# A change to a kernel

A Trainium2 kernel in raw Bass. Each change is traced through the code before it is run; then its result is given, and at the end why.

## The inputs

From the reference program:

~~~python
D_MODEL = 1024
BATCH = 1
SEQ = 512
DEPTH = 2
N_META = 16
POOL_WIDTH = D_MODEL // 2
POOL_WINDOWS = (2, 4, 8, 16)
POOL_GROUPS = len(POOL_WINDOWS)
POOL_GROUP_DIM = POOL_WIDTH // POOL_GROUPS
N_HEADS = 8
QK_NOPE_DIM = 64
QK_ROPE_DIM = 32
QK_HEAD_DIM = QK_NOPE_DIM + QK_ROPE_DIM
V_HEAD_DIM = 64
MLA_WIDTH = N_HEADS * V_HEAD_DIM
KV_LORA_RANK = 256
Q_LORA_RANK = 768
ROPE_THETA = 10000.0
NORM_EPS = 1e-6
Q_BLOCK = 128
MASK_VALUE = -1e30
IN_SPLITS = (POOL_WIDTH, POOL_WIDTH, Q_LORA_RANK, KV_LORA_RANK, QK_ROPE_DIM, MLA_WIDTH, D_MODEL, D_MODEL)
D_IN = sum(IN_SPLITS)
IN_SPLIT_POINTS = tuple(int(v) for v in np.cumsum(IN_SPLITS)[:-1])
DEPTH_2 = 1
N_ATTN_HEADS = 8
SUB_HEAD_DIM = 64
V_HEAD_DIM_2 = 2 * SUB_HEAD_DIM
ATTN_WIDTH = N_ATTN_HEADS * V_HEAD_DIM_2
LAMBDA_BASE = 0.8
LAMBDA_AMP = 0.6
LAMBDA_RATE = 0.3
LRU_WIDTH = 1024
LRU_BLOCKS = 8
LRU_BLOCK_DIM = LRU_WIDTH // LRU_BLOCKS
CONV_WIDTH = 4
CONV_PAD_LEFT = (CONV_WIDTH - 1) // 2
LRU_C = 8.0
def setup_inputs(seed=0):
    out = dict(first_inputs(seed))
    for name, value in second_inputs(seed + 1).items():
        if name != "x":
            out[name + "_2"] = value
    return out
def setup_inputs(seed=0):
    import zlib
    import numpy as np
    out = dict(_drawn_inputs(seed))
    spreads = {}
    factors = {'norm_gain': 3.384,
     'pool_scale': 7.432,
     'q_a_norm_gain': 8.0,
     'kv_a_norm_gain': 8.0,
     'q_norm_gain': 8.0,
     'k_norm_gain': 8.0,
     'b_gates_2': 47.126,
     'q_norm_gain_2': 24.272,
     'k_norm_gain_2': 12.934,
     'attn_subln_gain_2': 109.695,
     'lru_ba_2': 200.0,
     'lru_bi_2': 200.0,
     'norm2_gain_2': 9.779,
     'b_group_router_2': 34.634,
     'b_expert_router_2': 44.8,
     'norm1_gain_2': 3.254,
     'lambda_q1_2': 6.163,
     'lambda_k1_2': 5.797,
     'lambda_k2_2': 5.626,
     'conv_w_2': 27.728,
     'conv_b_2': 64.0,
     'lru_wa_2': 45.512,
     'lru_wi_2': 43.408,
     'lru_lambda_2': 41.824,
     'w_lru_o_2': 8.0}
    for name, (base, spread) in spreads.items():
        noise = np.random.default_rng([zlib.crc32(name.encode()), seed]).standard_normal(out[name].shape)
        drawn = base * np.exp(spread * noise) if base else spread * noise
        out[name] = __import__('jax').numpy.asarray(drawn.astype(out[name].dtype))
    for name, factor in factors.items():
        out[name] = (out[name] * factor).astype(out[name].dtype)
    return out
~~~

## The kernel

This version passes the check below. Parts that the changes do not touch are left out, as marked.

~~~python
import math
from contextlib import ExitStack
import numpy as np
import concourse.bass as bass
from concourse import mybir
from concourse.alu_op_type import AluOpType as ALU
F32 = mybir.dt.float32
I32 = mybir.dt.int32
F32R = mybir.dt.float32r
U32 = mybir.dt.uint32
ACT = mybir.ActivationFunctionType
AX = mybir.AxisListType
P = 128
D = 1024
# ... lines 15 to 20 left out
HEADS = 8
SPAN = 32
NOPE, ROPE, VD = 64, 32, 64
QK = NOPE + ROPE
QR, KVR = 768, 256
QC, KC = QR // P, KVR // P
# ... lines 27 to 32 left out
PAD = 16
LV = 22
C_U, C_Z, C_Q, C_ROPE, C_ZM, C_GP, C_GM = 0, 512, 1024, 2048, 2080, 2592, 3616
# ... lines 36 to 41 stand in the diff
SLOT_F = 4096
LOW = 2 * SLOT_F
# ... lines 44 to 48 left out
K_IOTA = K_LT + P
K_TOKEN = K_IOTA + P
K_FIRST = K_TOKEN + 4
K_ONES = K_FIRST + 16
OVER = 7
K_NTH = K_ONES + 48
K_OE = K_NTH + OVER
K_OT = K_OE + 48
K_END = K_OT + 48
S = SEQ
QT = S // P
# ... lines 60 to 62 left out
G2 = 14
DIRS = 2
# ... lines 65 to 70 stand in the diff
def constants():
    t = np.zeros((P, K_END), np.float32)
# ... lines 73 to 105 left out
class Counts:
# ... lines 107 to 111 left out
        self.layer, self.before = None, {}
    def mark(self, sem, label=None, by=1):
        if self.layer == 0:
            self.before.setdefault(sem.name, self.value.get(sem.name, 0))
        self.value[sem.name] = self.value.get(sem.name, 0) + by
        if label is not None:
            assert (sem.name, label, self.layer) not in self.marks, label
            self.marks[sem.name, label, self.layer] = (self.inside and self.inside[0], self.value[sem.name])
# ... lines 120 to 138 left out
    def at(self, sem, label, back=0):
        if self.known is None:
            return 1
        marks = self.known.marks
        if self.layer is not None and back and self.layer == 0:
            return self.known.before[sem.name]
        if self.layer is not None and (sem.name, label, self.layer) in marks:
            return marks[sem.name, label, self.layer - back][1]
        key = (sem.name, label, None)
        loop, v = marks[key if key in marks else (sem.name, label, LAYERS - 1)]
        return self._value(sem.name, loop, v, back)
# ... lines 150 to 158 left out
def program(nc, a, out, known=None, debug=None):
    n = Counts(known)
    mark, at, now = n.mark, n.at, n.now
    with ExitStack() as ctx:
        def sb(name, shape, dt=F32):
            return ctx.enter_context(nc.sbuf_tensor(name, shape, dt))
# ... lines 165 to 168 left out
        def sem(name):
            return ctx.enter_context(nc.semaphore(name))
# ... lines 171 to 183 left out
        trig, trig_split = sb_split("trig", [P, 2, T])
# ... lines 185 to 195 left out
        router = sb("router", [P, DC, GROUPS + EXPERTS])
        router_bias = sb("router_bias", [P, GROUPS + EXPERTS])
        logits = sb("logits", [P, QT, GROUPS + EXPERTS])
# ... lines 199 to 211 stand in the diff
        probs = [flat[:, i * T:(i + 1) * T] for i in range(3)]
        probsT = [flat[:, 3 * T + i * NT * P:3 * T + (i + 1) * NT * P].rearrange("p (j q) -> p j q", j=NT)
# ... lines 214 to 220 left out
        qkf = qk[:, :, :].rearrange("p c t -> p (c t)")
# ... lines 222 to 273 left out
        padf = upad[:, :, :].rearrange("p c t -> p (c t)")
# ... lines 275 to 279 left out
        rope2_a, rope2_b = v[:, 3, :], v[:, 4, :]
# ... lines 281 to 287 stand in the diff
        R_whole = o_split[:, :, :].rearrange("p c t -> p (c t)")
        vtok = v[:, :, :].rearrange("p c t -> p (c t)")
        flat_split = latent_split[:, :, :].rearrange("p c t -> p (c t)")
# ... lines 291 to 293 left out
        x_up = [flat_split[:, 2 * D:3 * D], vflat[:, 0:D]]
        x_low = [flat_split[:, 3 * D:4 * D], vflat[:, D:2 * D]]
        hid = vtok[:, 2 * D:2 * D + HID]
# ... lines 297 to 303 stand in the diff
        raw = [ring[:, i * SLOT_F:(i + 1) * SLOT_F] for i in (2, 0, 1)] + [hres[:, :, :].rearrange("p c t -> p (c t)")[:, 0:SLOT_F],
                                                                              qkf[:, 0:SLOT_F]]
# ... lines 306 to 313 left out
        R = o[:, :, :].rearrange("p c t -> p (c t)")
        acc = ctx.enter_context(nc.psum_tensor("acc", [P, ACCS, 2, 512], F32))
        psum_filled = sem("psum_filled")
        act_evacuated = sem("act_evacuated")
        dve_evacuated = sem("dve_evacuated")
        act_made = sem("act_made")
        dve_made = sem("dve_made")
# ... lines 321 to 334 left out
        stored = sem("stored")
        squared = sem("squared")
# ... lines 337 to 354 stand in the diff
        def tokens_only(label):
# ... lines 356 to 364 left out
        def rows(w, c0, c1):
# ... lines 366 to 392 left out
        def weight(name, of=ring):
            slot, k, m = shapes1[name]
            at_ = slot * (SLOT_F if name[-1] == "+" else SLOT_F // 2)
# ... lines 396 to 418 left out
        for over in ("+",):
# ... lines 420 to 450 left out
        def unit_tiles(u):
            tiles = [k2[:, i, :] for i in range(DC)] + [padf[:, i * S:(i + 1) * S] for i in range(4)]
# ... lines 453 to 467 left out
        def weight_up(jobs_, i):
            _, name, _ = jobs_[i]
            places = places_up(jobs_)
# ... lines 471 to 516 left out
        def _(sp):
# ... lines 518 to 577 left out
            for n.layer in range(LAYERS):
                for i, (name, src) in enumerate(layer_granules(n.layer)):
                    if n.layer or i >= 4:
                        load_granule(i, name, src)
                    if n.layer == LAYERS - 1 and name == "gm2":
# ... lines 583 to 585 left out
                        for x, gains in enumerate(("q_norm_gain_2", "k_norm_gain_2")):
                            sp.dma_start(gain2[:, x, :], a[gains].to_broadcast([P, SUB])).then_inc(const_loaded, 16)
# ... lines 588 to 596 left out
            for name in GRANULES2:
# ... lines 598 to 604 left out
                if name[:3] == "lru":
                    b0 = 4 * int(name[-1])
                    for kind, x in enumerate(("lru_wa_2", "lru_wi_2")):
                        for d in range(DIRS):
                            at_ = 8 * kind + 4 * d
# ... lines 610 to 615 left out
            def expert_weights(expert, over, kinds=("gate", "up", "down")):
                for x in kinds:
                    name = x + over
                    slot = shapes1[name][0]
                    sp.wait_ge(w_free[slot], at(w_free[slot], ("used", name), back=1))
                    sp.sem_inc(held, 1)
# ... lines 622 to 624 left out
            for i, (kind, e) in enumerate(granules):
# ... lines 626 to 635 left out
                elif slot == SLOTS:
                    sp.wait_ge(psum_filled, at(psum_filled, ("x_tok", QT - 1)))
                    sp.wait_ge(dve_made, at(dve_made, ("h3", DC - 1)))
                    sp.wait_ge(x_in[0], 16)
                else:
                    sp.wait_ge(h_stored, 16 * QT)
# ... lines 642 to 647 stand in the diff
            with sp.If(tiles > 0):
                with sp.Fori(0, tiles) as k:
# ... lines 650 to 658 stand in the diff
                sp.dma_start(debug, hres[:, :, :]).then_inc(stored, 16)
                sp.wait_ge(stored, 16 * QT + 16)
        @block.tensor
        def _(pe):
# ... lines 663 to 675 left out
            def done(ins, label):
                ins.then_inc(psum_filled, 1)
                mark(psum_filled, label)
# ... lines 679 to 765 left out
            for n.layer in range(LAYERS):
# ... lines 767 to 786 left out
                def unit(j):
                    kind, i = units[j]
                    t0, nt = TILES[i]
                    first, count, width = (0, QC, HEADS * QK // 2) if kind == "q" else (QC, KC, D // 2)
# ... lines 791 to 793 left out
                    for k in range(count):
# ... lines 795 to 804 left out
                        up, low = cn_up[first + k][:, t0:t0 + nt], cn_low[first + k][:, t0:t0 + nt]
# ... lines 806 to 868 left out
                def back(x):
# ... lines 870 to 1140 left out
            for j in range(2):
                pe.wait_ge(dve_made, at(dve_made, ("pick", j)))
# ... lines 1143 to 1150 left out
            BANK = {"g": acc[:, 0, 0, :], "eu": acc[:, 0, 1, :], "ht": acc[:, 3, 0, :], "pick": acc[:, 3, 1, :]}
# ... lines 1152 to 1170 left out
            def into_hidden(kind, e):
# ... lines 1172 to 1174 left out
                for half in range(2):
                    pe.wait_ge(w_low_made, 2 * i + half + 1)
                    if (kind, e) == ("gate", 0):
                        pe.wait_ge(dve_evacuated, at(dve_evacuated, ("xt_half" if half == 0 else "xt", 0)))
# ... lines 1179 to 1184 left out
                done(ins, (x, e))
            def turn_hidden(tag):
# ... lines 1187 to 1196 stand in the diff
                        c = half * HID // P // 2 + k
                        for side in range(2):
                            n_ = slice(side * 512, side * 512 + 512)
                            ins = three(TWO["y"][:, side, :], hu[:, c, :], hl[:, c, :], wu[:, k, n_], wl[:, k, n_],
# ... lines 1201 to 1207 stand in the diff
            def freed(name):
# ... lines 1209 to 1235 left out
            def hidden_of(e):
                pe.wait_ge(dve_evacuated, at(dve_evacuated, ("eu", e)))
                if e:
                    pe.wait_ge(act_evacuated, at(act_evacuated, ("ht", e - 1)))
                    pe.wait_ge(dve_evacuated, at(dve_evacuated, ("ht", e - 1)))
                turn_hidden(e)
            def down_of(e):
                pe.wait_ge(act_evacuated, at(act_evacuated, ("ht", e)))
# ... lines 1244 to 1250 stand in the diff
            gate_of(0)
            turn_expert(1)
            into_hidden("up", 0)
            for e in range(EXPERTS - 1):
                gate_of(e + 1)
                hidden_of(e)
# ... lines 1257 to 1264 stand in the diff
            tiles = pe.value_load(over_i[0:1, 0:1], min_val=0, max_val=OVER)
            with pe.If(tiles > 0):
                with pe.Fori(0, tiles) as k:
                    n.enter("over", k, 1)
# ... lines 1269 to 1276 stand in the diff
                    pe.wait_ge(act_evacuated, at(act_evacuated, ("xt", "+")))
                    into_hidden_over("g")
                    into_hidden_over("eu")
                    pe.wait_ge(dve_evacuated, at(dve_evacuated, ("eu", "+")))
                    turn_hidden("+")
                    pe.wait_ge(dve_evacuated, at(dve_evacuated, ("ht", "+")))
                    pe.wait_ge(act_evacuated, at(act_evacuated, ("y", "+"), back=1))
# ... lines 1284 to 1286 left out
        def _(act):
# ... lines 1288 to 1304 left out
            def upper(dst, src, label):
                nc.scalar.activation(dst, src, ACT.Copy).then_inc(act_made, 1)
                mark(act_made, label)
            def weights_upper(jobs_, i):
                if i < len(jobs_):
# ... lines 1310 to 1318 left out
                    elif jobs_ is JOBS_A:
                        if n.layer:
                            act.wait_ge(psum_filled, at(psum_filled, ("ym" if i < 2 else "out", DC - 1), back=1))
# ... lines 1322 to 1342 left out
            def h_upper(c, of):
# ... lines 1344 to 1346 left out
                nc.scalar.activation(h_up[c], hres[:, c, :], ACT.Copy, scale=vecs[:, g:g + 1]).then_inc(act_made, 1)
# ... lines 1348 to 1367 left out
            for n.layer in range(LAYERS):
# ... lines 1369 to 1433 left out
                def unit_turned(j):
# ... lines 1435 to 1440 left out
                    nc.scalar.activation((qT if kind == "q" else kT)[0:QK, :, t0:t0 + nt], src, ACT.Copy,
                                         scale=small[0:QK, g:g + 1]).then_inc(act_evacuated, 1)
# ... lines 1443 to 1460 left out
                def back(x):
# ... lines 1462 to 1569 left out
            def evacuated(ins, label):
                ins.then_inc(act_evacuated, 1)
                mark(act_evacuated, label)
            def made(ins, label):
                ins.then_inc(act_made, 1)
                mark(act_made, label)
# ... lines 1576 to 1743 left out
            def weights_up(j):
                if j >= 2 * len(granules):
                    return
                i, half = divmod(j, 2)
# ... lines 1748 to 1750 left out
                    act.wait_ge(dve_made, at(dve_made, ("lru_y", DC - 1)))
# ... lines 1752 to 1758 stand in the diff
                elif j >= UPS and half:
# ... lines 1760 to 1779 left out
            for i in range(QT):
                evacuated(nc.scalar.activation(h_tok[:, i, :].rearrange("t (k p) -> t p k", k=DC),
                                               both(("h_tok", i)).rearrange("t (p k) -> t p k", k=DC), ACT.Copy,
                                               scale=inv_tok[:, i:i + 1]), ("h_tok", i))
            for i in range(QT):
                evacuated(nc.scalar.activation(x_tok[:, i, :], both(("x_tok", i)), ACT.Copy), ("x_tok", i))
                if i == 1:
# ... lines 1787 to 1792 stand in the diff
            def gated(tag):
# ... lines 1794 to 1808 stand in the diff
                    evacuated(nc.scalar.activation(x_up[e][:, 0:HID], acc[:, 1, 0, :], ACT.Copy), ("xt_half", e))
# ... lines 1810 to 1813 left out
                if e >= 2:
                    act.wait_ge(psum_filled, at(psum_filled, ("eu", e - 2)))
                evacuated(nc.scalar.activation(x_up[e % 2], acc[:, 1, :, :].rearrange("p a b -> p (a b)"), ACT.Copy),
                          ("xt", e))
            def expert_gated(e):
                act.wait_ge(psum_filled, at(psum_filled, ("g", e)))
                if e:
                    act.wait_ge(psum_filled, at(psum_filled, ("ht", e - 1)))
# ... lines 1822 to 1836 stand in the diff
                weights_up(j)
            expert_turned(0)
            expert_turned(1)
# ... lines 1840 to 1851 stand in the diff
                    expert_turned(e + 2)
                weights_up(j + 6)
                weights_up(j + 7)
# ... lines 1855 to 1863 stand in the diff
                with act.Fori(0, tiles) as k:
# ... lines 1865 to 1874 stand in the diff
                dve.wait_ge(psum_filled, at(psum_filled, label))
# ... lines 1876 to 1878 left out
            def chain(ins):
                ins.then_inc(dve_step, 1)
                mark(dve_step)
                dve.wait_ge(dve_step, now(dve_step))
            def made(ins, label):
                ins.then_inc(dve_made, 1)
                mark(dve_made, label)
            def evacuated(ins, label):
                ins.then_inc(dve_evacuated, 1)
                mark(dve_evacuated, label)
            stt, ts = nc.vector.scalar_tensor_tensor, nc.vector.tensor_scalar
# ... lines 1890 to 1956 left out
                evacuated(nc.vector.tensor_copy(sin_tok[:, :, half_:], src[:, 1, :, half_:]), "trig")
# ... lines 1958 to 1968 left out
            for n.layer in range(LAYERS):
# ... lines 1970 to 1992 left out
                def halves(x):
# ... lines 1994 to 2034 left out
                def mixed(g):
# ... lines 2036 to 2038 left out
                    first = const[:, K_CNT + g * PAD:K_CNT + (g + 1) * PAD]
# ... lines 2040 to 2105 left out
                def back(x):
# ... lines 2107 to 2410 left out
            def weights_low(j):
                i, half = divmod(j, 2)
                dve.wait_ge(w_up_made, j + 1)
                nc.vector.tensor_tensor(granule_half(i, half, "low"), granule_half(i, half, "raw"),
                                        granule_half(i, half, "up").bitcast(F32), ALU.subtract).then_inc(w_low_made, 1)
# ... lines 2416 to 2426 left out
            def r(at_, *dims):
                x = R[:, at_:at_ + math.prod(dims)]
                return x if len(dims) == 1 else x.rearrange("p (a b) -> p a b", a=dims[0])
            def spread(x, count):
                return x.unsqueeze(2).to_broadcast([P, x.shape[1], count])
# ... lines 2432 to 2444 left out
            other, own = four.unsqueeze(2).to_broadcast(shape), four.unsqueeze(3).to_broadcast(shape)
# ... lines 2446 to 2465 left out
            by_choice = [P, 2, QT, 16]
# ... lines 2467 to 2472 left out
            def pick(dst, place):
                iota = late(K_IOTA, P).unsqueeze(1).to_broadcast([P, QT, P])
                return tt(dst, iota, place.to_broadcast([P, QT, P]), ALU.is_equal)
            for j in range(2):
                made(pick(picks_whole[j], R[:, R_SLOT + 4 * j:R_SLOT + 4 * j + 4].unsqueeze(2)), ("pick", j))
            evacuated(nc.vector.tensor_copy(R[:, R_P:R_P + 80], src[:, 0:80]), "places")
            evacuated(nc.vector.tensor_copy(rows_of[:, 0:EXPERTS], result2("rows_of")[:, 0:EXPERTS]), "rows_of")
            dve.wait_ge(act_made, at(act_made, "shares"))
            chain(tt(R[:, R_X + 16:R_X + 80], R[:, R_X + 16:R_X + 80], R[:, R_R + 16:R_R + 80], ALU.mult))
            chain(nc.vector.tensor_reduce(R[:, R_S:R_S + 20], r(R_X, 20, 4), AX.X, ALU.add))
            chain(nc.vector.reciprocal(R[:, R_S:R_S + 20], R[:, R_S:R_S + 20]))
# ... lines 2484 to 2489 stand in the diff
                if e == 0:
                    for half, label in enumerate(("xt_half", "xt")):
# ... lines 2492 to 2497 left out
                if e >= 2:
                    dve.wait_ge(psum_filled, at(psum_filled, ("eu", e - 2)))
                evacuated(tt(x_low[e % 2], acc[:, 1, :, :].rearrange("p a b -> p (a b)"), x_up[e % 2].bitcast(F32),
                             ALU.subtract), ("xt", e))
            def expert_hidden(e):
                dve.wait_ge(psum_filled, at(psum_filled, ("eu", e)))
                dve.wait_ge(act_evacuated, at(act_evacuated, ("g", e)))
# ... lines 2505 to 2513 stand in the diff
            for e in range(EXPERTS - 1):
# ... lines 2515 to 2520 left out
                expert_hidden(e + 1)
# ... lines 2522 to 2533 stand in the diff
            flags = R[:, R_A:R_A + 48]
            chain(nc.vector.tensor_tensor_scan(R[:, R_A + 48:R_A + 96], late(K_ONES, 48), flags, 0.0,
# ... lines 2536 to 2542 left out
            chain(nc.vector.tensor_reduce(over_t[:, :], lst2, AX.X, ALU.add))
            chain(tt(lst, lst, late(K_OE, 48).unsqueeze(1).to_broadcast(shape), ALU.mult))
# ... lines 2545 to 2575 stand in the diff
                evacuated(tt(hid_by_chunk, hid_by_chunk, acc[:, 0, 1, :].rearrange("s (p k) -> s k p", k=HID // P), ALU.mult), ("eu", tag))
            def hidden_turned(tag):
                dve.wait_ge(psum_filled, at(psum_filled, ("ht", tag)))
                evacuated(nc.vector.tensor_copy(hid_t, acc[:, 3, 0, :].rearrange("p (k s) -> p k s", s=P)),
                          ("ht", tag))
# ... lines 2581 to 2608 stand in the diff
            mark(pool_step)
# ... lines 2610 to 2613 left out
            def chain(ins):
                ins.then_inc(pool_step, 1)
                mark(pool_step)
                pool.wait_ge(pool_step, now(pool_step))
# ... lines 2618 to 2633 left out
            def low_part(dst, src, up, of, label):
                pool.wait_ge(act_made, at(act_made, of))
                nc.gpsimd.tensor_tensor(dst, src, up.bitcast(F32), ALU.subtract).then_inc(pool_made, 1)
# ... lines 2637 to 2641 left out
            for n.layer in range(LAYERS):
                pool.wait_ge(square_sum, at(square_sum, "sum", back=1))
                for c in range(1, QC + KC):
                    first = 0 if c < QC else QC
# ... lines 2646 to 2648 left out
                    if c == first + 1:
                        pool.wait_ge(act_evacuated, at(act_evacuated, ("c", first)))
# ... lines 2651 to 2694 left out
            def weights2_lower(i):
                label, name, j = JOBS_2[i]
                pool.wait_ge(act_made, at(act_made, ("wup",) + label))
                nc.gpsimd.tensor_tensor(columns2(name, j, ring_split), columns2(name, j), weight2_up(i).bitcast(F32),
                                        ALU.subtract).then_inc(pool_made, 1)
# ... lines 2700 to 2719 left out
            for c in range(DC):
                pool.wait_ge(act_evacuated, at(act_evacuated, ("lg", c)))
                nc.gpsimd.tensor_tensor(gelu[c], gelu[c], inv2, ALU.mult).then_inc(pool_made, 1)
# ... lines 2723 to 2731 stand in the diff
                pool.wait_ge(act_made, at(act_made, ("sq2", c)))
# ... lines 2733 to 2738 left out
            pool.wait_ge(dve_evacuated, at(dve_evacuated, "rows_of"))
            for e in range(EXPERTS):
                if e >= 2:
# ... lines 2742 to 2747 stand in the diff
                with pool.Fori(0, tiles) as k:
                    n.enter("over", k, 1)
                    pool.wait_ge(dve_made, at(dve_made, ("rows_of", "+")))
                    pool.sem_inc(held, 1)
# ... lines 2752 to 2765 stand in the diff
       "norm1_gain_2", "w_in_2", "b_gates_2", "q_norm_gain_2", "k_norm_gain_2", "lambda_q1_2", "lambda_k1_2",
# ... lines 2767 to 2787 left out
~~~

## The check

Each version is built for the chip and then run in the instruction-level simulator with its race detector on. The run must end, and the outputs must be finite and agree with the reference within bounds. A version can fail by a data race, a semaphore race, a deadlock, NaN or inf, wrong values, a read of memory that it has not written, or a refusal by the build. The simulator fills memory that was never written with NaN and refuses most reads of bytes that still belong to an earlier tile.

## Change 1, to the kernel above

~~~diff
--- before.py
+++ after.py
@@ -36,6 +36,7 @@
 R_L, R_A, R_B, R_R, R_S, R_X, R_M, R_W, R_P, R_Q, R_WT, R_END = (
     0, 80, 400, 720, 800, 824, 904, 968, 1032, 1112, 1176, 1184)
 R_V = 1200
+R_BY, R_WS, R_TW, R_WP = 1880, 2008, 2024, 2032
 R_KEY, R_TOP, R_SLOT = R_A, R_A + 128, R_A + 132
 R_SEL, R_TO = (R_B, R_B + 64), (R_B + 128, R_B + 192)
 SLOTS = 3
@@ -65,6 +66,8 @@
 TAPS = 4
 GROUPS, EPG = 4, 4
 EXPERTS = GROUPS * EPG
+ADDED = 2
+FETCHED = EXPERTS - ADDED
 HID = 512
 V_N1, V_N2, V_BG, V_SUB, V_CW, V_CB, V_BA, V_BI, V_LM, V_END = (
     0, 8, 16, 32, 33, 65, 73, 89, 105, 121)
@@ -199,13 +202,14 @@
         rt = sb("rt", [P, 1, 8])
         rows_of = sb("rows_of", [P, EXPERTS + 1], U32)
         back_rows = sb("back_rows", [P, 8], U32)
+        added_rows = sb("added_rows", [P, ADDED], U32)
         over_i = sb("over_i", [P, 1 + OVER], I32)
         over_t = sb("over_t", [P, OVER])
         inv = sb("inv", [P, T])
         def late(k, count):
             return rope_w[:, k - K_TIE:k - K_TIE + count]
         h_rows = nc.dram_tensor("h_rows", (S, D), F32, kind="Internal").ap()
-        y_rows = nc.dram_tensor("y_rows", ((EXPERTS + OVER) * P, D), F32, kind="Internal").ap()
+        y_rows = nc.dram_tensor("y_rows", ((FETCHED + 1) * P, D), F32, kind="Internal").ap()
         qT, kT = qk[:, 0:HEADS, :], qk[:, HEADS:, :]
         cq, ckv = latent[:, 0:QC, :], latent[:, QC:, :]
         flat = latent[:, :, :].rearrange("p c t -> p (c t)")
@@ -281,7 +285,6 @@
         PAIRS = 16
         x_tok = workf[:, 0:QT * D].rearrange("p (i d) -> p i d", i=QT)
         h_tok = qkf[:, 0:QT * D].rearrange("p (i d) -> p i d", i=QT)
-        returned = qkf[:, 0:8 * D].rearrange("p (i d) -> p i d", i=8)
         zpf = zp[:, :, :].rearrange("p c t -> p (c t)")
         picks, picks_whole = ([x[:, :, :].rearrange("p c t -> p (c t)")[:, i * 512:(i + 1) * 512]
                                .rearrange("p (i s) -> p i s", i=QT) for i in range(2)] for x in (trig, trig_split))
@@ -297,7 +300,9 @@
         hid_by_chunk, hid_by_run = hid.rearrange("s (k p) -> s k p", p=P), hid.rearrange("s (k p) -> s p k", p=P)
         by_run = lambda x: x.rearrange("s (p k) -> s p k", k=HID // P)
         ht_up, ht_low = kropef_split[:, 0:HID], kropef_split[:, HID:2 * HID]
+        last_up, last_low = flat_split[:, 3 * D:3 * D + HID], flat_split[:, 3 * D + HID:4 * D]
         y_out = gate[:, :, :].rearrange("p c t -> p (c t)")[:, 0:D]
+        y_last = flat[:, 2 * D:3 * D]
         x_exp = flat[:, 2 * D:3 * D].rearrange("p (k s) -> p k s", k=DC)
         hid_t = kropef[:, 0:HID].rearrange("p (k s) -> p k s", k=HID // P)
         RAW, UPS, HALF_W = 5, 6, SLOT_F // 2
@@ -337,18 +342,15 @@
         square_sum = sem("square_sum")
         sum_step = sem("sum_step")
         y_zeroed = sem("y_zeroed")
-        summed = sem("summed")
         raw_loaded = [sem(f"raw_loaded{i}") for i in range(RAW)]
         w_up_made = sem("w_up_made")
         w_low_made = sem("w_low_made")
         first_half = sem("first_half")
         x_in = [sem(f"x_in{i}") for i in range(2)]
-        combined = sem("combined")
         h_stored = sem("h_stored")
         x_gathered = sem("x_gathered")
-        y_stored = sem("y_stored")
         y_main = sem("y_main")
-        all_stored = sem("all_stored")
+        y_added = sem("y_added")
         rows_back = [sem(f"rows_back{i}") for i in range(QT)]
         held = sem("held")
         TOKENS = {"z", "pg", "gp", "yp", "zm", "gm", "ym", "out"}
@@ -642,6 +644,9 @@
                     sp.wait_ge(x_in[0], 16)
                 sp.dma_start(raw[slot], a[f"w_expert_{kind}_2"][0, e].rearrange("(p k) n -> p (k n)", p=P))\
                     .then_inc(raw_loaded[slot], 16)
+            for i in range(QT):
+                sp.wait_ge(rows_back[i], 32)
+                sp.dma_start(out[0, i * P:(i + 1) * P, :], x_tok[:, i, :]).then_inc(stored, 16)
             sp.wait_ge(psum_filled, at(psum_filled, ("y", EXPERTS - 1)))
             sp.wait_ge(dve_made, at(dve_made, "over"))
             tiles = sp.value_load(over_i[0:1, 0:1], min_val=0, max_val=OVER)
@@ -650,9 +655,6 @@
                     n.enter("over", k, 1)
                     expert_weights(sp.value_load(over_i[0:1, bass.ds(k + 1, 1)], min_val=0, max_val=EXPERTS - 1), "+")
                     n.leave()
-            for i in range(QT):
-                sp.wait_ge(combined, i + 1)
-                sp.dma_start(out[0, i * P:(i + 1) * P, :], x_tok[:, i, :]).then_inc(stored, 16)
             sp.wait_ge(stored, 16 * QT)
             if debug is not None:
                 sp.wait_ge(dve_evacuated, at(dve_evacuated, ("out2", DC - 1)))
@@ -1187,10 +1189,11 @@
                 for k in range(HID // P):
                     ins = nc.tensor.transpose(BANK["ht"][:, k * P:(k + 1) * P], hid[:, k * P:(k + 1) * P], ident)
                 done(ins, ("ht", tag))
-            def out_of_hidden(e):
+            def out_of_hidden(e, halves=range(2)):
                 i = granule_no["down", e]
-                hu, hl = (t.rearrange("p (k s) -> p k s", k=HID // P) for t in (ht_up, ht_low))
-                for half in range(2):
+                hu, hl = (t.rearrange("p (k s) -> p k s", k=HID // P)
+                          for t in ((ht_up, ht_low) if e < EXPERTS - 1 else (last_up, last_low)))
+                for half in halves:
                     pe.wait_ge(w_low_made, 2 * i + half + 1)
                     wu, wl = granule_half(i, half, "up"), granule_half(i, half, "low")
                     for k in range(HID // P // 2):
@@ -1201,7 +1204,8 @@
                                         c == 0, c == HID // P - 1)
                     if half == 0:
                         ins.then_inc(first_half, 1)
-                done(ins, ("y", e))
+                if half == 1:
+                    done(ins, ("y", e))
             def weights_of(name):
                 slot = shapes1[name][0]
                 pe.wait_ge(w_loaded[slot], at(w_loaded[slot], name))
@@ -1244,7 +1248,22 @@
                 pe.wait_ge(dve_evacuated, at(dve_evacuated, ("ht", e)))
                 if e:
                     pe.wait_ge(act_evacuated, at(act_evacuated, ("y", e - 1)))
-                out_of_hidden(e)
+                out_of_hidden(e, range(1) if e == EXPERTS - 2 else range(2))
+            def slot_weights():
+                pe.wait_ge(dve_made, at(dve_made, "by_choice"))
+                for j in range(2):
+                    for i in range(QT):
+                        at_ = R_BY + 64 * j + 16 * i
+                        ins = nc.tensor.matmul(BANK["pick"][:, 0:EXPERTS], picks_whole[j][:, i, :].bitcast(F32), R[:, at_:at_ + EXPERTS],
+                                               start=(j == 0 and i == 0), stop=(j == 1 and i == QT - 1))
+                done(ins, "slot_weights")
+            def rows_added():
+                for x in range(ADDED):
+                    pe.wait_ge(dve_made, at(dve_made, ("added_pick", x)))
+                    for i in range(QT):
+                        ins = nc.tensor.matmul(BANK["pick"][:, 32 + x:33 + x], picks[x][:, i, :], late(K_TOKEN + i, 1),
+                                               start=(i == 0), stop=(i == QT - 1))
+                done(ins, "added_rows")
             keep_busy(BANK["pick"], 4, const[:, 0:512])
             turn_expert(0)
             keep_busy(BANK["pick"], 2, const[:, 0:512])
@@ -1257,8 +1276,13 @@
                 into_hidden("up", e + 1)
                 if e + 2 < EXPERTS:
                     turn_expert(e + 2)
+                if e == 0:
+                    slot_weights()
+                if e == 4:
+                    rows_added()
                 down_of(e)
             hidden_of(EXPERTS - 1)
+            out_of_hidden(EXPERTS - 2, range(1, 2))
             down_of(EXPERTS - 1)
             pe.wait_ge(dve_made, at(dve_made, "over"))
             pe.wait_ge(act_evacuated, at(act_evacuated, ("y", EXPERTS - 1)))
@@ -1269,8 +1293,8 @@
                     pe.wait_ge(dve_made, at(dve_made, ("pick", "+")))
                     pe.sem_inc(held, 1)
                     for i in range(QT):
-                        ins = nc.tensor.matmul(BANK["pick"][:, 0:1], picks[0][:, i, :],
-                                               late(K_TOKEN + i, 1), start=(i == 0), stop=(i == QT - 1))
+                        ins = nc.tensor.matmul(BANK["pick"][:, 0:2], picks[0][:, i, :],
+                                               R[:, R_TW + 2 * i:R_TW + 2 * i + 2], start=(i == 0), stop=(i == QT - 1))
                     done(ins, ("pick", "+"))
                     pe.wait_ge(x_gathered, at(x_gathered, ("x", "+")))
                     turn_tokens(("xt", "+"), x_gath[0])
@@ -1752,7 +1776,7 @@
                 elif j == 2:
                     act.wait_ge(psum_filled, at(psum_filled, ("yl", DC - 1)))
                 elif j == 3:
-                    act.wait_ge(y_zeroed, 16 * OVER)
+                    act.wait_ge(y_zeroed, 16)
                 elif j < UPS:
                     act.wait_ge(psum_filled, at(psum_filled, "logits"))
                     act.wait_ge(psum_filled, at(psum_filled, ("h_tok", QT - 1)))
@@ -1787,6 +1811,7 @@
                     act.wait_ge(dve_made, at(dve_made, "shifted"))
                     made(nc.scalar.activation(R[:, R_X:R_X + 80], R[:, R_X:R_X + 80], ACT.Exp), "shares")
             def turned(label):
+                act.wait_ge(y_added, at(y_added, ("y", "+"), back=1))
                 act.wait_ge(psum_filled, at(psum_filled, label))
                 evacuated(nc.scalar.activation(x_exp, acc[:, 1, :, :].rearrange("p a (k s) -> p (a k) s", s=P),
                                                ACT.Copy), label)
@@ -1794,15 +1819,11 @@
                 act.wait_ge(psum_filled, at(psum_filled, ("g", tag)))
                 act.wait_ge(dve_evacuated, at(dve_evacuated, ("ht", tag), back=1))
                 evacuated(nc.scalar.activation(hid_by_run, by_run(acc[:, 0, 0, :]), ACT.Silu), ("g", tag))
-            def results(over, row):
+            def results(over):
                 act.wait_ge(psum_filled, at(psum_filled, ("y", over)))
-                act.wait_ge(y_stored, at(y_stored, ("y", over), back=1))
-                evacuated(nc.scalar.activation(y_out, acc[:, 2, :, :].rearrange("p a b -> p (a b)"), ACT.Copy),
-                          ("y", over))
-                act.wait_ge(act_evacuated, at(act_evacuated, ("y", over)))
-                act.sem_inc(held, 1)
-                act.dma_start(y_rows[bass.ds(row, P), :], y_out).then_inc(y_stored, 16)
-                mark(y_stored, ("y", over), 16)
+                act.wait_ge(dve_made, at(dve_made, ("rows_of", over)))
+                evacuated(nc.scalar.activation(y_out, acc[:, 2, :, :].rearrange("p a b -> p (a b)"), ACT.Copy,
+                                               scale=R[:, R_WP:R_WP + 1]), ("y", over))
             def expert_turned(e):
                 if e == 0:
                     act.wait_ge(psum_filled, at(psum_filled, ("xt_half", e)))
@@ -1822,15 +1843,22 @@
                 evacuated(nc.scalar.activation(hid_by_run, by_run(acc[:, 0, 0, :]), ACT.Silu), ("g", e))
             def hidden_up(e):
                 act.wait_ge(psum_filled, at(psum_filled, ("ht", e)))
-                if e:
+                if e == EXPERTS - 1:
+                    act.wait_ge(psum_filled, at(psum_filled, ("eu", e - 1)))
+                elif e:
                     act.wait_ge(psum_filled, at(psum_filled, ("y", e - 1)))
-                evacuated(nc.scalar.activation(ht_up, acc[:, 3, 0, :], ACT.Copy), ("ht", e))
+                evacuated(nc.scalar.activation(ht_up if e < EXPERTS - 1 else last_up, acc[:, 3, 0, :], ACT.Copy), ("ht", e))
             def expert_out(e):
                 act.wait_ge(psum_filled, at(psum_filled, ("y", e)))
-                if e:
+                if e == 0:
+                    act.wait_ge(dve_made, at(dve_made, "slot_weights"))
+                elif e <= FETCHED:
                     act.wait_ge(y_main, 16 * e)
-                evacuated(nc.scalar.activation(y_out, acc[:, 2, :, :].rearrange("p a b -> p (a b)"), ACT.Copy),
-                          ("y", e))
+                evacuated(nc.scalar.activation(y_out if e < EXPERTS - 1 else y_last,
+                                               acc[:, 2, :, :].rearrange("p a b -> p (a b)"), ACT.Copy,
+                                               scale=R[:, R_WS + e:R_WS + e + 1]), ("y", e))
+                if e >= FETCHED:
+                    return
                 act.wait_ge(act_evacuated, at(act_evacuated, ("y", e)))
                 act.dma_start(y_rows[e * P:(e + 1) * P, :], y_out).then_inc(y_main, 16)
             for j in range(EARLY_SPLITS, UPS):
@@ -1840,12 +1868,14 @@
             expert_gated(0)
             for e in range(EXPERTS - 1):
                 j = 2 * granule_no["gate", e + 1]
+                if e == FETCHED:
+                    expert_out(e - 1)
                 weights_up(j + 2)
                 weights_up(j + 3)
                 weights_up(j + 4)
                 expert_gated(e + 1)
                 hidden_up(e)
-                if e:
+                if e and e < FETCHED:
                     expert_out(e - 1)
                 weights_up(j + 5)
                 if e + 2 < EXPERTS:
@@ -1855,9 +1885,6 @@
             hidden_up(EXPERTS - 1)
             expert_out(EXPERTS - 2)
             expert_out(EXPERTS - 1)
-            act.sem_inc(y_stored, 1)
-            mark(y_stored)
-            act.wait_ge(y_main, 16 * EXPERTS)
             act.wait_ge(dve_made, at(dve_made, "over"))
             tiles = act.value_load(over_i[0:1, 0:1], min_val=0, max_val=OVER)
             with act.If(tiles > 0):
@@ -1865,10 +1892,8 @@
                     n.enter("over", k, 1)
                     turned(("xt", "+"))
                     gated("+")
-                    results("+", k * P + EXPERTS * P)
+                    results("+")
                     n.leave()
-            act.wait_ge(y_stored, tiles * 16 + 1)
-            act.sem_inc(all_stored, 1)
         @block.vector
         def _(dve):
             def result(label):
@@ -2484,6 +2509,8 @@
             chain(tt(r(R_S + 4, 4, 4), r(R_S + 4, 4, 4), spread(R[:, R_S:R_S + 4], 4), ALU.mult))
             chain(tt(r(R_W, 16, 4), r(R_X + 16, 16, 4), spread(R[:, R_S + 4:R_S + 20], 4), ALU.mult))
             chain(tt(R[:, R_W:R_W + 64], R[:, R_W:R_W + 64], R[:, R_M:R_M + 64], ALU.mult))
+            made(tt(r(R_BY, 2, 64), r(R_SEL[0], 2, 64), R[:, R_W:R_W + 64].unsqueeze(1).to_broadcast([P, 2, 64]), ALU.mult),
+                 "by_choice")
             for j in range(EARLY_SPLITS, UPS):
                 weights_low(j)
             def expert_low(e):
@@ -2505,9 +2532,41 @@
                 evacuated(tt(hid_by_chunk, hid_by_chunk, acc[:, 0, 1, :].rearrange("s (p k) -> s k p", k=HID // P), ALU.mult), ("eu", e))
             def hidden_low(e):
                 dve.wait_ge(act_evacuated, at(act_evacuated, ("ht", e)))
-                if e:
+                if e and e < EXPERTS - 1:
                     dve.wait_ge(psum_filled, at(psum_filled, ("y", e - 1)))
-                evacuated(tt(ht_low, acc[:, 3, 0, :], ht_up.bitcast(F32), ALU.subtract), ("ht", e))
+                up, low = (ht_up, ht_low) if e < EXPERTS - 1 else (last_up, last_low)
+                evacuated(tt(low, acc[:, 3, 0, :], up.bitcast(F32), ALU.subtract), ("ht", e))
+            places = r(R_Q, QT, 16)
+            tokens_of = late(K_TOKEN, QT).unsqueeze(2).to_broadcast([P, QT, 16])
+            def slot_weights():
+                dve.wait_ge(psum_filled, at(psum_filled, "slot_weights"))
+                made(nc.vector.tensor_copy(R[:, R_WS:R_WS + EXPERTS], acc[:, 3, 1, 0:EXPERTS]), "slot_weights")
+            def places_of_all():
+                counts = R[:, R_P + 64:R_P + 80].unsqueeze(1).to_broadcast([P, QT, 16])
+                chain(stt(out=places, in0=r(R_P, QT, 16), scalar=-2.0, in1=tokens_of, op0=ALU.mult, op1=ALU.add))
+                chain(tt(places, places, counts, ALU.add))
+                chain(ts(R[:, R_V:R_V + 64], R[:, R_M:R_M + 64], -1.0, 1.0, ALU.mult, ALU.add))
+                chain(tt(R[:, R_Q:R_Q + 64], R[:, R_Q:R_Q + 64], R[:, R_V:R_V + 64], ALU.mult))
+                chain(tt(R[:, R_Q:R_Q + 64], R[:, R_Q:R_Q + 64], R[:, R_P:R_P + 64], ALU.add))
+            def added_pick(x):
+                e = FETCHED + x
+                made(pick(picks[x], places[:, :, e:e + 1]), ("added_pick", x))
+            def added_rows_kept():
+                dve.wait_ge(psum_filled, at(psum_filled, "added_rows"))
+                made(nc.vector.tensor_copy(added_rows[:, :], acc[:, 3, 1, 32:32 + ADDED]), "added_rows")
+            def rows_fetched():
+                base, ok, row = (R[:, x:x + 8] for x in (R_S, R_S + 8, R_WT))
+                own, slot = late(K_TOKEN, 1), R[:, R_SLOT:R_SLOT + 8]
+                first = late(K_FIRST, 16).unsqueeze(1).to_broadcast([P, 8, 16])
+                chain(tt(r(R_KEY, 8, 16), r(R_SEL[0], 8, 16), first, ALU.mult))
+                chain(nc.vector.tensor_reduce(base, r(R_KEY, 8, 16), AX.X, ALU.add))
+                chain(ts(ok, slot, float(P), None, ALU.is_lt))
+                chain(stt(out=ok, in0=base, scalar=float(FETCHED * P), in1=ok, op0=ALU.is_lt, op1=ALU.mult))
+                chain(stt(out=row, in0=base, scalar=-float(FETCHED * P + 1), in1=slot, op0=ALU.add, op1=ALU.add))
+                chain(ts(row, row, own, None, ALU.subtract))
+                chain(tt(row, row, ok, ALU.mult))
+                chain(ts(row, row, own, float(FETCHED * P), ALU.add, ALU.add))
+                made(nc.vector.tensor_copy(back_rows[:, :], row), "back_rows")
             expert_low(0)
             expert_low(1)
             expert_hidden(0)
@@ -2522,12 +2581,19 @@
                 if e + 2 < EXPERTS:
                     expert_low(e + 2)
                 weights_low(j + 6)
+                if e == EXPERTS - 2:
+                    hidden_low(EXPERTS - 1)
                 weights_low(j + 7)
-            hidden_low(EXPERTS - 1)
-            chain(stt(out=R[:, R_Q:R_Q + 64], in0=R[:, R_P:R_P + 64], scalar=1.0, in1=R[:, R_M:R_M + 64],
-                      op0=ALU.add, op1=ALU.mult))
-            chain(ts(R[:, R_Q:R_Q + 64], R[:, R_Q:R_Q + 64], -1.0, None, ALU.add))
-            places = r(R_Q, QT, 16)
+                if e == 0:
+                    slot_weights()
+                elif e == 1:
+                    places_of_all()
+                elif e - 2 < ADDED:
+                    added_pick(e - 2)
+                elif e == 4:
+                    added_rows_kept()
+                elif e == 5:
+                    rows_fetched()
             counts = R[:, R_P + 64:R_P + 80].unsqueeze(1).to_broadcast([P, 3, 16])
             edges = late(K_OT, 48).rearrange("p (t e) -> p t e", t=3)
             chain(tt(r(R_A, 3, 16), counts, edges, ALU.is_gt))
@@ -2545,31 +2611,6 @@
             chain(nc.vector.tensor_reduce(R[:, R_B + 1:R_B + 1 + OVER], lst, AX.X, ALU.add))
             chain(nc.vector.tensor_copy(R[:, R_B:R_B + 1], R[:, R_A + 95:R_A + 96]))
             made(nc.vector.tensor_copy(over_i[:, :], R[:, R_B:R_B + 1 + OVER]), "over")
-            first = late(K_FIRST, 16).unsqueeze(1).to_broadcast([P, QT, 16])
-            chain(tt(r(R_V, QT, 16), r(R_P, QT, 16), first, ALU.add))
-            base = R[:, R_A + 48:R_A + 96]
-            step = R[:, R_A + 96:R_A + 144]
-            chain(ts(base, base, float(P), float((EXPERTS - 1) * P + 1), ALU.mult, ALU.add))
-            chain(tt(base, base, late(K_OT, 48), ALU.subtract))
-            chain(tt(step[:, 16:48], base[:, 16:48], base[:, 0:32], ALU.subtract))
-            chain(tt(step[:, 0:16], base[:, 0:16], late(K_FIRST, 16), ALU.subtract))
-            for t in range(3):
-                beyond = r(R_A + 144, QT, 16)
-                chain(ts(beyond, r(R_P, QT, 16), float(P * (t + 1)), None, ALU.is_ge))
-                chain(tt(beyond, beyond, step[:, 16 * t:16 * t + 16].unsqueeze(1).to_broadcast([P, QT, 16]),
-                         ALU.mult))
-                chain(tt(r(R_V, QT, 16), r(R_V, QT, 16), beyond, ALU.add))
-            chain(tt(R[:, R_V:R_V + 64], R[:, R_V:R_V + 64], R[:, R_M:R_M + 64], ALU.mult))
-            chain(nc.vector.tensor_reduce(R[:, R_S:R_S + 4], r(R_V, QT, 16), AX.X, ALU.max))
-            chain(nc.vector.tensor_reduce(R[:, R_S + 4:R_S + 8], r(R_V, QT, 16), AX.X, ALU.add))
-            chain(tt(r(R_A, QT, 16), r(R_V, QT, 16), spread(R[:, R_S:R_S + 4], 16), ALU.is_equal))
-            chain(tt(R[:, R_A:R_A + 64], R[:, R_A:R_A + 64], R[:, R_W:R_W + 64], ALU.mult))
-            chain(nc.vector.tensor_reduce(R[:, R_WT:R_WT + 4], r(R_A, QT, 16), AX.X, ALU.add))
-            chain(tt(R[:, R_A:R_A + 64], R[:, R_W:R_W + 64], R[:, R_A:R_A + 64], ALU.subtract))
-            chain(nc.vector.tensor_reduce(R[:, R_WT + 4:R_WT + 8], r(R_A, QT, 16), AX.X, ALU.add))
-            chain(tt(R[:, R_S + 4:R_S + 8], R[:, R_S + 4:R_S + 8], R[:, R_S:R_S + 4], ALU.subtract))
-            chain(ts(R[:, R_S:R_S + 8], R[:, R_S:R_S + 8], -1.0, None, ALU.add))
-            made(nc.vector.tensor_copy(back_rows[:, :], R[:, R_S:R_S + 8]), "back_rows")
             def hidden(tag):
                 dve.wait_ge(psum_filled, at(psum_filled, ("eu", tag)))
                 dve.wait_ge(act_evacuated, at(act_evacuated, ("g", tag)))
@@ -2581,28 +2622,23 @@
             dve.wait_ge(dve_made, at(dve_made, "over"))
             tiles = dve.value_load(over_i[0:1, 0:1], min_val=0, max_val=OVER)
             with dve.If(tiles > 0):
+                which = R[:, R_TW:R_TW + 2 * QT].rearrange("p (i x) -> p i x", x=2)
+                chain(nc.vector.tensor_copy(which[:, :, 0:1], late(K_TOKEN, QT).unsqueeze(2)))
                 with dve.Fori(0, tiles) as k:
                     n.enter("over", k, 1)
                     expert = dve.value_load(over_i[0:1, bass.ds(k + 1, 1)], min_val=0, max_val=EXPERTS - 1)
                     mine = R[:, R_A:R_A + 4]
+                    chain(nc.vector.tensor_copy(which[:, :, 1:2], r(R_W, QT, 16)[:, :, bass.ds(expert, 1)]))
                     chain(nc.vector.tensor_copy(mine.unsqueeze(2), places[:, :, bass.ds(expert, 1)]))
                     chain(ts(mine, mine, over_t[:, bass.ds(k, 1)], None, ALU.subtract))
                     made(pick(picks[0], mine.unsqueeze(2)), ("pick", "+"))
                     dve.wait_ge(psum_filled, at(psum_filled, ("pick", "+")))
+                    dve.wait_ge(y_added, at(y_added, ("y", "+"), back=1))
+                    chain(nc.vector.tensor_copy(R[:, R_WP:R_WP + 1], acc[:, 3, 1, 1:2]))
                     made(nc.vector.tensor_copy(rows_of[:, 0:1], acc[:, 3, 1, 0:1]), ("rows_of", "+"))
                     hidden("+")
                     hidden_turned("+")
                     n.leave()
-            for i in range(QT):
-                dve.wait_ge(rows_back[i], 32)
-                for j in range(2):
-                    ins = stt(out=x_tok[:, i, :], in0=returned[:, 2 * i + j, :],
-                              scalar=R[:, R_WT + 4 * j + i:R_WT + 4 * j + i + 1], in1=x_tok[:, i, :],
-                              op0=ALU.mult, op1=ALU.add)
-                    if j == 0:
-                        ins.then_inc(summed, 1)
-                        dve.wait_ge(summed, i + 1)
-                ins.then_inc(combined, 1)
         @block.gpsimd
         def _(pool):
             nc.gpsimd.memset(vrows2, 0.0).then_inc(pool_step, 1)
@@ -2723,9 +2759,7 @@
                 mark(pool_made, ("lgs", c))
             pool.wait_ge(dve_made, at(dve_made, ("lru_y", DC - 1)))
             chain(nc.gpsimd.memset(padf[:, 0:D], 0.0))
-            for k in range(OVER):
-                pool.dma_start(y_rows[(EXPERTS + k) * P:(EXPERTS + k + 1) * P, :], padf[:, 0:D])\
-                    .then_inc(y_zeroed, 16)
+            pool.dma_start(y_rows[FETCHED * P:(FETCHED + 1) * P, :], padf[:, 0:D]).then_inc(y_zeroed, 16)
             for c in range(1, DC - 1):
                 if c == 1:
                     pool.wait_ge(act_made, at(act_made, ("sq2", 0)))
@@ -2742,6 +2776,27 @@
                     pool.wait_ge(psum_filled, at(psum_filled, ("xt", e - 2)))
                 nc.gpsimd.indirect_dma_start(x_gath[e % 2], None, h_rows,
                                              bass.IndirectOffsetOnAxis(rows_of[:, e:e + 1], 0)).then_inc(x_in[e % 2], 16)
+            pool.wait_ge(dve_made, at(dve_made, "back_rows"))
+            pool.wait_ge(act_evacuated, at(act_evacuated, ("x_tok", QT - 1)))
+            pool.wait_ge(y_zeroed, 16)
+            pool.wait_ge(y_main, 16 * FETCHED)
+            for j in range(2):
+                for i in range(QT):
+                    if j:
+                        pool.wait_ge(rows_back[i], 16)
+                    nc.gpsimd.indirect_dma_start(x_tok[:, i, :], None, y_rows,
+                                                 bass.IndirectOffsetOnAxis(back_rows[:, 4 * j + i:4 * j + i + 1], 0),
+                                                 compute_op=ALU.add).then_inc(rows_back[i], 16)
+            def add_rows(rows, source):
+                nc.gpsimd.indirect_dma_start(out[0], bass.IndirectOffsetOnAxis(rows, 0), source, None,
+                                             compute_op=ALU.add).then_inc(y_added, 16)
+            pool.wait_ge(stored, 16 * QT)
+            pool.wait_ge(dve_made, at(dve_made, "added_rows"))
+            for x in range(ADDED):
+                pool.wait_ge(act_evacuated, at(act_evacuated, ("y", FETCHED + x)))
+                add_rows(added_rows[:, x:x + 1], y_out if x < ADDED - 1 else y_last)
+                mark(y_added, None, 16)
+                pool.wait_ge(y_added, 16 * (x + 1))
             pool.wait_ge(dve_made, at(dve_made, "over"))
             tiles = pool.value_load(over_i[0:1, 0:1], min_val=0, max_val=OVER)
             with pool.If(tiles > 0):
@@ -2752,14 +2807,12 @@
                     nc.gpsimd.indirect_dma_start(x_gath[0], None, h_rows,
                                                  bass.IndirectOffsetOnAxis(rows_of[:, 0:1], 0)).then_inc(x_gathered, 16)
                     mark(x_gathered, ("x", "+"), 16)
+                    pool.wait_ge(act_evacuated, at(act_evacuated, ("y", "+")))
+                    pool.sem_inc(held, 1)
+                    add_rows(rows_of[:, 0:1], y_out)
+                    mark(y_added, ("y", "+"), 16)
+                    pool.wait_ge(y_added, at(y_added, ("y", "+")))
                     n.leave()
-            pool.wait_ge(dve_made, at(dve_made, "back_rows"))
-            pool.wait_ge(all_stored, 1)
-            for i in range(QT):
-                for j in range(2):
-                    nc.gpsimd.indirect_dma_start(returned[:, 2 * i + j, :], None, y_rows,
-                                                 bass.IndirectOffsetOnAxis(back_rows[:, 4 * j + i:4 * j + i + 1], 0))\
-                        .then_inc(rows_back[i], 16)
     return n
 _IN = ("x", "positions", "meta_tokens", "norm_gain", "w_in", "pool_w_group", "pool_scale", "pool_w_up",
        "q_a_norm_gain", "kv_a_norm_gain", "w_q_b", "w_kv_b", "q_norm_gain", "k_norm_gain", "mla_w_up", "w_out",
~~~

### Trace

1. Hunks in order.
- Constants: `R_BY, R_WS, R_TW, R_WP = 1880, 2008, 2024, 2032`; `ADDED = 2`, `FETCHED = 14`.
- Memory: `added_rows` is new, `y_rows` shrinks to 15 tiles, `returned` goes. `last_up`/`last_low` are `flat_split` columns 3072..4095, `y_last` is `flat` 2048..3071.
- Semaphores: `summed`, `combined`, `y_stored`, `all_stored` go, `y_added` comes.
- SP stores `out` earlier, after `rows_back`.
- PE: `out_of_hidden` takes halves; `slot_weights` and `rows_added` use acc[:,3,1]; the overflow pick has two columns.
- ACT: results are scaled by routing weight; experts 14 and 15 are not stored in `y_rows`.
- - DVE: `by_choice` comes before the expert loop; slot weights, filled places, `added_rows` and `back_rows` move into it; the final combine goes.
- Pool: gathers add into `x_tok`, scatters add into `out`.

2. Columns of `R`. `R_BY` is 1880..2007 (2*64), `R_WS` 2008..2023, `R_TW` 2024..2031, `R_WP` 2032. They are mutually disjoint and above `R_V` scratch 1200..1263. The placing of `lst` and the width of `o` are left out. No printed line overlaps these columns.

3. Slot weights. DVE writes SEL[j]*W with layout 64j+16i+e; PE reads `at_ = R_BY + 64 * j + 16 * i` after `by_choice`. With `picks_whole` as lhsT, out[slot, e] is the routing weight, and 0 for an empty slot or a slot of 128 and above. Could `picks[0]` share bytes with `picks_whole[0]` (both from `sb_split`)? It is rewritten at DVE trip 2, after DVE waited for `psum_filled` "slot_weights" at trip 0. That wait orders it.

4. Does DVE's wait at trip 0 close a cycle? PE trip 0 runs gate 1, hidden 0, up 1, turn 2, slot_weights, down 0. Its needs on DVE stand before DVE's loop or earlier in DVE's trip 0. ACT first waits for "slot_weights" in `expert_out(0)`, at trip 1. No cycle. `rows_added` at PE trip 4 needs picks from DVE trips 2 and 3, and DVE reads the result at the end of trip 4.

5. Bank acc[:,3,1]: DVE reads columns 0:16 at trip 0; PE next writes it after `("added_pick", 0)`, later on DVE. `hidden_of` transposes use acc[:,3,0], another bank. The two `rows_added` groups each finish before the next start, so the second's cleared bits harm nothing, as the Trainium skill's PSUM page describes: bits are cleared, data kept.

6. Places. A chosen token gets P. An unchosen one gets P + (-2P + token + count) = count + token - P, its rank among the unchosen placed behind the chosen. With 512 tokens, the places are a permutation of 0..511. So each tile of 128 names 128 distinct tokens. This matters: the Trainium skill's DMA page warns that repeated rows in one accumulating scatter lose additions. The permutation closes that question. Fillers have weight 0. For main experts, the gathered filler token may differ from the scatter's filler, but its y is scaled by 0 and finite.

7. `rows_fetched`. The removed code formed row + 1 = place + `K_FIRST`, so `K_FIRST` is 128e+1. For e=13, base is 1665 < 1792; for e=14, 1793, not. Row = (128e + slot - 1792 - own)*ok + own + 1792. Good choice: 128e+slot; otherwise 1792+p, a zero row inside 1920 rows. `R_KEY` is 80..207, `R_SLOT` 212..219: disjoint. `chain` waits after each step.

8. Last experts on PE. Trip 14: gate 15, hidden 14, up 15, half 0 of down 14; then hidden 15, half 1, down 15. In `out_of_hidden`, half 0 alone gives only `first_half`; half 1 alone gives `done`. The group in acc[:,2] stays open across hidden 15, which writes acc[:,3,0]; no clear hits acc[:,2].

9. Counts, assuming the consumption order gate, up, down: gate 15 is granule 44, up 45, down 14 is 46, down 15 is 47, so j = 88 at trip 14. Half 0 of 46 needs `w_low_made` 93 (j+4), half 1 needs 94 (j+5). DVE's `hidden_low(15)` stands before `weights_low(95)`. It waits for ACT ht 15, which follows `weights_up(95)`; that needs buffers of gate 15, already consumed, not a later DVE step. PE reaches ht 15 without `weights_low(95)`. No cycle.

10. ACT trip 14 begins with `expert_out(13)`, waiting for y 13. PE's down 13 needs low halves up to index 87, j+5 of trip 13 (j=82), done on both engines. PE's down 14 needs act y 13, which ACT then gives. Progress holds. `expert_out(14)` waits `y_main` 224, so `y_out` is free; `expert_out(15)` uses `y_last` instead.

11. `last_up`/`last_low` overlay `x_low[0]`; `y_last` overlays `x_up[0]`. Both last serve expert 14. `hidden_up(15)` waits `("eu", 14)`, after all PE reads; `hidden_low(15)` waits for ACT ht 15. y 15 comes later still. Expert 15 reads `x_up[1]`, `x_low[1]` in `vflat`. The accesses are ordered.

12. Gathers. Pool waits `back_rows`, `("x_tok", QT - 1)`, `y_zeroed` 16, `y_main` 16*14. All read rows are written. The second add of each i waits `rows_back[i]` 16, which the accumulate rule demands; SP stores after 32. An accumulate from GpSimd is what the DMA page allows.

13. Scatters. Pool waits `stored` 64, the full count for four stores, then `added_rows`, then act y 14; it waits 16 before y 15 and then 32. Each add is alone in flight.

14. Overflow loop. `y_added` stands at 32 before it; back=1 gives 32+16k. DVE waits for it before rewriting `R_WP` and `rows_of`; ACT's `turned` waits before overwriting `y_last` through `x_exp`; `results` waits `("rows_of", "+")`, so `y_out` is free transitively. PE's two-column pick reads `R_TW` after `("pick", "+")`; DVE rewrites it only after `psum_filled` pick of the prior trip. `x_exp`, `hid_t` and acc[:,2] keep their waits.

15. Removed waits. ACT's `y_main` 16*EXPERTS and `all_stored` are replaced by Pool's 224; `combined` by SP's `rows_back` 32. With zero tiles, Pool still waits 32 before ending. Whether omitted lines name a removed semaphore cannot be seen.

16. Weighing. No fault was found. The riskiest access is the accumulating scatter to `out`; uniqueness comes from `places_of_all` and order from `pool.wait_ge(y_added, 16 * (x + 1))` and `pool.wait_ge(stored, 16 * QT)`. The remaining risk is in unseen `R` placement and the accumulate form's acceptance. The forecast is a pass.

Verdict before the run: it passes the check (chance of passing: 79 in 100).

### Result

The version passed the check. It also gave the right result on a Trainium2 chip.

## Why change 1 passed

A near version read memory that it had not written, or went out of bounds:

~~~text
RuntimeError: Attempt to read data for sbuf tensor trig (id: 32) accessed memory that's potentially conflicting with
  - trig_split (line 169, 
~~~

From that version to this one:

~~~diff
--- before.py
+++ after.py
@@ -1255,5 +1255,5 @@
                     for i in range(QT):
                         at_ = R_BY + 64 * j + 16 * i
-                        ins = nc.tensor.matmul(BANK["pick"][:, 0:EXPERTS], picks[j][:, i, :], R[:, at_:at_ + EXPERTS],
+                        ins = nc.tensor.matmul(BANK["pick"][:, 0:EXPERTS], picks_whole[j][:, i, :].bitcast(F32), R[:, at_:at_ + EXPERTS],
                                                start=(j == 0 and i == 0), stop=(j == 1 and i == QT - 1))
                 done(ins, "slot_weights")
~~~

The easiest break was the operand name in `slot_weights`. Before the expert loop DVE writes the one-hot tables with `made(pick(picks_whole[j], ...), ("pick", j))`. Those are views of `trig_split`; `picks` are views of `trig`, the other name returned by `sb_split("trig", ...)`.

The near version read `picks[j]` there. Its message names a read of `trig` whose bytes potentially conflict with `trig_split`, so the bytes still belonged to the other tensor. This version reads `picks_whole[j][:, i, :].bitcast(F32)`: it keeps the owner's name and changes only the type, likely to match the float32 operand from `R`. The rule comes from the message and the check's text. Whether the near version would harm a chip: not run.

`rows_added` may read `picks[x]`, because `added_pick` first rewrites those bytes under that name. It does so at DVE trips 2 and 3, after trip 0's wait for "slot_weights", so the old reader is done.

The accumulating scatter into `out` was the other risk. The Trainium skill's DMA page says that a row repeated within one such DMA keeps only one addend. `places_of_all` gives unchosen tokens count + token - P, so places do not repeat, and `pool.wait_ge(y_added, 16 * (x + 1))` keeps one scatter in flight.

The trace in hindsight. Steps 6 and 13 carry the pass for the scatter, step 12 for the gathers. Step 3 is incomplete: it asked whether `picks[0]` shares bytes with `picks_whole[0]` and closed only the ordering, not the name under which the bytes may be read, which is what the near version broke. Recounts hold: j = 88 at trip 14, `w_low_made` 93 and 94, `y_main` 224, 1920 rows. Step 2 rested on left-out placing of `lst` and the width of `o`, step 9 on an assumed granule order, step 15 on unseen uses of removed semaphores. The pass, with the right result on the chip, settles those doubts and step 16's doubt about the accumulate form.

To carry over. When a new matmul reuses a table held in a buffer with two names, check which name wrote the bytes last and read through that name, with a bitcast if the type differs; ordering alone does not satisfy the simulator's ownership check.
